# A change to a kernel

A Trainium2 kernel in raw Bass. Each change is traced through the code before it is run; then its result is given, and at the end why.

## The inputs

From the reference program:

~~~python
D_MODEL = 1024
BATCH = 1
SEQ = 256
DEPTH = 2
GRID_W = 64
CTX_LEN = 256
HEAD_DIM = 64
EPS = 1e-6
NEG = -1e30
FOURIER_WIDTH = D_MODEL // 2
FOURIER_GROUPS = 4
FOURIER_GROUP_CH = FOURIER_WIDTH // FOURIER_GROUPS
WIN_Q_HEADS = (D_MODEL // 2) // HEAD_DIM
WIN_KV_HEADS = 2
WIN_RADIUS = 128
WIN_BLOCK = 128
EV_IN_WIDTH = FOURIER_WIDTH + (WIN_Q_HEADS + 2 * WIN_KV_HEADS) * HEAD_DIM
EV_OUT_WIDTH = FOURIER_WIDTH + WIN_Q_HEADS * HEAD_DIM
NA_HEADS = D_MODEL // HEAD_DIM
NA_KH = 8
NA_KW = 16
ROPE_THETA = 10000.0
ROPE_FREQS = HEAD_DIM // 4
D_FF = ((8 * D_MODEL // 3 + 255) // 256) * 256
N_EVEN = (DEPTH + 1) // 2
N_ODD = DEPTH // 2
DEPTH_2 = 1
N_META = 16
D_HY = 512
HY_GROUPS = 8
HY_SHORT = 3
HY_EMB = 33
HY_BANDS = (HY_EMB - 1) // 2
HY_FFN = 64
HY_TARGET = 1e-2
HY_DECAY_HI = 0.3
HY_DECAY_LO = 1.5
D_RG = 1024
RG_HEADS = 8
RG_HEAD_DIM = D_RG // RG_HEADS
RG_CONV = 4
RG_C = 8.0
PEER_HEADS = 8
N_KEYS = 128
N_EXPERTS = N_KEYS * N_KEYS
D_KEY = 256
def setup_inputs(seed=0):
    out = dict(first_inputs(seed))
    for name, value in second_inputs(seed + 1).items():
        if name != "x":
            out[name + "_2"] = value
    return out
def setup_inputs(seed=0):
    import zlib
    import numpy as np
    out = dict(_drawn_inputs(seed))
    spreads = {}
    factors = {'norm1_g': 5.924,
     'norm2_g': 3.662,
     'ev_q_norm': 8.0,
     'ev_k_norm': 8.0,
     'ev_sink': 8.0,
     'od_q_norm': 8.0,
     'od_k_norm': 8.0,
     'od_rel_bias': 8.0,
     'g_final_2': 24.985,
     'b_gate_2': 54.832,
     'hy_freq_2': 37.477,
     'rg_gate_b_2': 200.0,
     'g_ffn_2': 200.0,
     'meta_2': 8.0,
     'g_mix_2': 8.0,
     'hy_conv_b_2': 8.0,
     'hy_w1_2': 2.699,
     'hy_b1_2': 2.699,
     'hy_w2_2': 2.814,
     'hy_b2_2': 3.702,
     'hy_w3_2': 2.704,
     'hy_b3_2': 3.581,
     'rg_conv_b_2': 64.0,
     'rg_gate_w_2': 18.192,
     'rg_lambda_2': 60.672}
    for name, (base, spread) in spreads.items():
        noise = np.random.default_rng([zlib.crc32(name.encode()), seed]).standard_normal(out[name].shape)
        drawn = base * np.exp(spread * noise) if base else spread * noise
        out[name] = __import__('jax').numpy.asarray(drawn.astype(out[name].dtype))
    for name, factor in factors.items():
        out[name] = (out[name] * factor).astype(out[name].dtype)
    return out
~~~

## The kernel

This version passes the check below. Parts that the changes do not touch are left out, as marked.

~~~python
from contextlib import ExitStack
import numpy as np
import concourse.bass as bass
from concourse import mybir
F32 = mybir.dt.float32
F32R = mybir.dt.float32r
U32 = mybir.dt.uint32
ALU = mybir.AluOpType
ACT = mybir.ActivationFunctionType
AX = mybir.AxisListType.X
P = 128
D = 1024
DC = D // P
L = 256
C = 256
T = L + C
QT = L // P
FF = 2816
FC = FF // P
HD = 64
EPS = 1e-6
NEG = -1e30
META = 16
LT = META + L
HY = 512
HC = HY // P
RC = 8
EMB = 33
HF = 64
FQ = 384
TTW = [128, 128, LT - 256]
KEYS = 128
# ... lines 33 to 38 stand in the diff
RING = 6
PARTS = 3
LB = 3
LOWEST = -3.0e38
OWN1 = 3
OWNP = 5
CONDW = 42
GROUP = 2
STREAM = [("ada0a", 16), ("ev_in", 10), ("ada0b", 32), ("ada1a", 16), ("ev_out", 8), ("ffn_gu0", 2 * FC), ("ffn_d0", FC),
          ("od_in", 24), ("ada1b", 32), ("od_out", 8), ("ffn_gu1", 2 * FC), ("ffn_d1", FC),
          ("w_in2a", 16), ("rg_gate0", 2), ("w_in2b", 12), ("w_in2c", 6), ("rg_gate1", 2), ("w_in2d", 10), ("rg_out", 8),
          ("hy_out", 4), ("w_out2", 8), ("wq", 16), ("peer0", AHEAD), ("peerx", EXTRA),
          ("peer", 2 * KEYS - DONE)]
SLOT = {}
_at = 0
for _n, _c in STREAM:
    SLOT[_n] = _at
    _at += _c
NSLOTS = _at
SPLIT = ("ev_in", "ev_out", "ffn_gu0", "ffn_d0", "od_in", "ffn_gu1", "ffn_d1", "w_in2a", "w_in2b", "w_in2c", "w_in2d",
         "wq", "peer0", "peer")
ORD = {}
KIND = []
_n = [0, 0]
for _name, _c in STREAM:
    _k = _name in SPLIT
    ORD[_name] = _n[_k]
    for _i in range(_c):
        KIND.append((_k, _n[_k], _name, _i))
        _n[_k] += 1
HALF = RING // 2
_base = SLOT["peerx"]
KEEP = [(_base + HALF + _i) % RING for _i in range(HALF)]
# ... lines 72 to 81 stand in the diff
    LAST.append(_held[_r][-1] if _r in _held else None)
    _held.setdefault(_r, []).append(_s)
    LOADS.append(len(_held[_r]))
TILES = [("ev_in", 10), ("ev_out", 8), ("ffn_gu0", 2 * FC), ("ffn_d0", 8), ("od_in", 16), ("od_out", 8),
         ("ffn_gu1", 2 * FC), ("ffn_d1", 8), ("w_in2a", 16), ("rg_gate0", 16), ("w_in2b", 12),
         ("w_in2c", 6), ("rg_gate1", 16), ("w_in2d", 10), ("rg_out", 8), ("hy_out", 8), ("w_out2", 8), ("wq", 16), ("peer0", AHEAD)]
TILE = {}
_at = 0
for _n, _c in TILES:
    TILE[_n] = _at
    _at += _c
PARAMS = [("c", 16), ("ada_b", 96), ("n1g", 16), ("n2g", 16), ("gmix", 8), ("gffn", 8), ("qkg", 4),
          ("sink", 8), ("hcw", 36), ("hcb", 12), ("hskip", 4), ("rcw", 64), ("rcb", 16), ("rgb", 32),
          ("rlam", 16), ("bgate", 16), ("hyb", 4)]
MIX = [(_n, _j) for _n in ("w_in2a", "w_in2b", "w_in2c", "w_in2d") for _j in range(dict(TILES)[_n])]
PAR = {}
_at = 0
for _n, _c in PARAMS:
    PAR[_n] = _at
    _at += _c
NPAR = _at
X0 = 0
H0 = 4096
P0 = 12288
SQ0 = 20480
R0 = 26624
# ... lines 108 to 124 left out
XC0, RG0, IG0, TG0, HFW0 = (14144 + 2176 * _i for _i in range(5))
# ... lines 126 to 172 left out
def extra_until(q):
    return 0 if q < 0 else min(EXTRA * DC, DC + (EXTRA - 1) * DC * (q + 1) // EXTRA_HALVES)
# ... lines 175 to 179 left out
def build(nc, t, out):
    with ExitStack() as ctx:
        small_zone = ctx.enter_context(nc.sbuf_tensor("small_zone", [P, NSMALL], F32))
        ring = ctx.enter_context(nc.sbuf_tensor("weight_ring", [P, RING * 1024], F32))
# ... lines 184 to 215 left out
        w_parts = ctx.enter_context(nc.sbuf_tensor("w_parts", [P, PARTS * 2 * 1024], F32R))
# ... lines 217 to 228 left out
        wp = [w_parts[:, r * 2048:(r + 1) * 2048].rearrange("p (h n) -> p h n", h=2) for r in range(PARTS)]
        ap_ = a_parts[:, :].rearrange("p (r h n) -> p r h n", r=3, h=2)
        twins = [ctx.enter_context(nc.psum_tensor(f"banks{2 * i}", [P, 1024], F32)) for i in range(4)]
        bank = [twins[i // 2][:, i % 2 * 512:(i % 2 + 1) * 512] for i in range(8)]
# ... lines 233 to 253 left out
        kept = [ring[:, r * 1024 + j * L:r * 1024 + (j + 1) * L] for r in KEEP for j in range(1024 // L)]
# ... lines 255 to 259 left out
        landed = [sem(f"weights_landed{r}") for r in range(RING)]
# ... lines 261 to 360 left out
        gate_psum = sem("expert_gates_summed")
        gate_copied = sem("expert_gates_copied")
        extra_ready = sem("extra_expert_products_ready")
        extra_gelu = sem("extra_expert_gelu_ready")
        extra_gated = sem("extra_expert_activations_gated")
        fin_hi = sem("input_high_parts")
        seeded = sem("residual_in_sum")
# ... lines 368 to 371 left out
        gate_kept = sem("later_gates_copied")
# ... lines 373 to 379 left out
        ea_ready = sem("expert_activations_ready")
        ev_used = sem("expert_activations_used")
# ... lines 382 to 423 left out
        mask_e = view(MASKE0, QT, T)
        bias = [[view(BIAS0 + (2 * qt + g) * 8 * L, 8, L) for g in range(2)] for qt in range(QT)]
        mask_o = view(MASKO0, QT, L)
        stat = view(ST0, 4, 2 * UNITS)
        QKN = [5, 16]
        CHUNKS = [[(4 + j, T, j // 4, SQ0 + j * T, R0 + j * T) for j in range(5)],
                  [(j, [L, T][j // 8], 2 + j // 8, SQ10 + j % 2 * T, R10 + j % 2 * T) for j in range(16)]]
        def keys_of(l, qt):
            return T if l == 1 or qt < QT else C
        def pairs(l):
            return [(pair, qt) for pair in range(ATT[l]["pairs"]) for qt in range(ATT[l]["qt"])]
        def head(half):
            return slice(64 * half, 64 * half + 64)
        def evacuated(eng, name, count):
            eng.wait_ge(tile_free, TILE[name] + count)
        VBANKS = [[3, 6, 7, 2], [0, 1, 3, 6]]
        def down_blocks(m):
            return min(FC, (FC * (m + 1) - 1) // 8 + 3)
        block = ctx.enter_context(nc.Block())
        @block.sync
        def _(sp):
            def load(s):
                sp.dma_start(slot(s), t["stream"][s, :, :]).then_inc(landed[PLACE[s]], 16)
            for s in range(RING):
                load(s)
# ... lines 449 to 456 stand in the diff
                    return extra_ready, i + 1
                if name in ("ada0a", "ada1a") and KIND[last + 1][0]:
                    return ada_rows, 1 + (name == "ada1a")
                if KIND[last + 1][0]:
                    return tile_free, TILE[name] + dict(TILES)[name]
                return blocks_used, n + 2
            s = RING
            while s < NSLOTS:
                sem_, v = release(s)
                run = 1
                while (s + run < NSLOTS and release(s + run) == (sem_, v + run)
                       and PLACE[s + run] == (PLACE[s] + run) % RING and LAST[s + run] == s + run - RING):
                    run += 1
                if run < 2 * RING or LAST[s] != s - RING:
                    sp.wait_ge(sem_, v)
                    load(s)
                    s += 1
                    continue
                with sp.Fori(0, run // RING) as i:
                    for j in range(RING):
                        sp.wait_ge(sem_, i * RING + (v + j))
                        src = t["stream"][bass.ds(i * RING + (s + j), 1), :, :].rearrange("a p n -> p (a n)")
                        sp.dma_start(slot(s + j), src).then_inc(landed[PLACE[s + j]], 16)
                s += run // RING * RING
            for tt in range(QT):
# ... lines 482 to 485 left out
        def _(pe):
            def weights(s, i=None):
                v = 16 * LOADS[s]
                pe.wait_ge(landed[PLACE[s]], v if i is None else i * 16 + v)
                return slot(s).rearrange("p (k m) -> p k m", k=8)
            def bank_of(n, i=None):
                if n >= LB:
                    pe.wait_ge(tile_free, n - LB + 1 if i is None else i * RING + (n - LB + 1))
                return bank[n % LB]
            def project(name, count, rhs, w, start=0, until=None, normed_by=None):
                s0, n0 = SLOT[name], TILE[name]
                def tile(j, i=None):
                    wb = weights(s0 + j, i)
                    o = bank_of(n0 + j, i)
                    for k in range(DC):
                        if j == 0 and normed_by is not None:
# ... lines 502 to 510 left out
                rounds = count // RING
                if rounds >= 2:
                    with pe.Fori(0, rounds) as i:
                        for j in range(RING):
                            tile(j, i)
                    rest = range(rounds * RING, count)
# ... lines 517 to 520 left out
            def packed(name, tiles, chunks, rhs, w):
                for m in range(tiles):
                    o = bank_of(TILE[name] + m)
                    for k in range(chunks):
                        b = m * chunks + k
                        if b % 8 == 0:
                            wb = weights(SLOT[name] + b // 8)
# ... lines 528 to 531 left out
            def ada(phase, name, b, row, first, last):
                wb = weights(SLOT[name] + b).rearrange("p k m -> p (k m)")
# ... lines 534 to 578 left out
            def project_and_sum(name, rhs, w, k, phase=None):
                for m in range(DC):
                    project(name, DC, rhs, w, m, m + 1)
                    if m == 0 and phase is not None:
# ... lines 583 to 709 left out
            def split_block(n, i=None, parts=None):
                pe.wait_ge(w_lo, n + 1 if i is None else i * RING + (n + 1))
                return (fwp if parts is None else parts)[n % PARTS].rearrange("p h (k m) -> p h k m", k=DC)
            def split_tile(name, j, w, i=None, k_norm=None):
                wb = split_block(ORD[name] + j, i)
                o = bank_of(TILE[name] + j, i)
                for k in range(DC):
                    if k_norm is not None:
# ... lines 718 to 737 left out
            def gate_up(l, w):
                name = f"ffn_gu{l}"
                rounds = 2 * FC // RING
                split_first(name, w, 2 * l + 1)
                for j in range(2, RING):
                    split_tile(name, j, w)
                with pe.Fori(1, rounds) as i:
                    for j in range(RING):
                        split_tile(name, j, w, i)
                for j in range(rounds * RING, 2 * FC):
# ... lines 748 to 822 left out
            def rg_gates(d):
                pe.wait_ge(xc_ready, d + 1)
                name = f"rg_gate{d}"
                for m in range(16):
                    o = bank_of(TILE[name] + m)
                    if m % 8 == 0:
                        wb = weights(SLOT[name] + m // 8)
# ... lines 830 to 967 left out
            for e in range(AHEAD):
                query_tile("peer0", e)
            evacuated(pe, "peer0", AHEAD)
            pe.wait_ge(picks_ready, 1)
            for n, at in enumerate((E1F0, E2F0, GV0)):
                for tt in range(QT):
                    mm = pe.transpose(bank[n][:, tt * P:(tt + 1) * P], view(at, QT, P)[:, tt, :], ident)
                mm.then_inc(picks_t, 1)
            pe.wait_ge(picks_copied, 3)
            one1, one2 = view(OH10, 16, P), second_rows[:, :].rearrange("p (j n) -> p j n", j=16)
            def extra_step(n):
                x, k = divmod(n, DC)
                wb = weights(SLOT["peerx"] + x) if k == 0 else slot(SLOT["peerx"] + x).rearrange("p (k m) -> p k m", k=8)
                if k == 0 and x >= 2:
                    pe.wait_ge(extra_gelu, x - 1)
                mm = pe.matmul(bank[5 + x % 2][:, 0:L], wb[:, k, :], N2[:, k, :], start=(k == 0), stop=(k == DC - 1))
                if k == DC - 1:
                    mm.then_inc(extra_ready, 1)
            def gate_tokens(q):
                h = q % 2
                pe.wait_ge(oh1, (q + 1) * OWN1)
                pe.wait_ge(oh2, q + 1)
                if q >= 2:
                    pe.wait_ge(gate_copied, q - 1)
                for j in range(8):
                    if j == OWN1:
                        pe.wait_ge(oh1_act, q + 1)
                    if j == OWNP:
                        pe.wait_ge(oh1_pool, q + 1)
                    mm = pe.matmul(twins[h][:, j * P:(j + 1) * P], one1[:, 8 * h + j, :], one2[:, 8 * h + j, :],
# ... lines 998 to 1015 stand in the diff
                pe.wait_ge(w_lo, B + b + 1 if i is None else i * RING + (B + b + 1))
                w = wp[(B + b) % PARTS].rearrange("p h (k m) -> p h k m", k=DC)
                for k in range(DC):
                    for n, (hw, hx) in enumerate(TERMS):
                        mm = pe.matmul(bank[e % 3][:, 0:L], w[:, hw, k, :], n2p[:, hx, k, :],
                                       start=(k == 0 and n == 0), stop=(k == DC - 1 and n == 2))
                        if k == 0 and n == 0:
                            mm.then_inc(parts_begun, 1)
                mm.then_inc(eu_ready, 1)
            def spread(e, b, i=None, last=False):
                pe.wait_ge(ea_ready, e + 1 if i is None else i * 3 + (e + 1))
                pe.wait_ge(w_lo, B + b + 1 if i is None else i * RING + (B + b + 1))
                for n in range(4):
                    for m, (ha, hw) in enumerate(TERMS):
                        mm = pe.matmul(acc[n][:, :], ap_[:, e % 3, ha, (n // 2) * P:(n // 2 + 1) * P],
                                       wp[(B + b) % PARTS][:, hw, (n % 2) * 512:(n % 2 + 1) * 512], start=False,
                                       stop=(last and m == 2), skip_group_check=True)
                        if n == 0 and m == 0:
                            mm.then_inc(parts_begun, 1)
                    if last:
                        mm.then_inc(acc_ready, 1)
                if not last:
# ... lines 1038 to 1043 stand in the diff
                spread(e, 2 * e + 2 - DONE)
            with pe.Fori(1, (KEYS - DONE) // 3) as i:
                for e in range(DONE, DONE + 3):
                    up(e + 1, 2 * e + 1 - DONE, i)
                    spread(e, 2 * e + 2 - DONE, i)
            for e in range(DONE + (KEYS - DONE) // 3 * 3, KEYS):
                if e + 1 < KEYS:
                    up(e + 1, 2 * e + 1 - DONE)
                spread(e, min(2 * e + 2, 2 * KEYS - 1) - DONE, last=(e == KEYS - 1))
        @block.scalar
        def _(act):
            links = [0]
            def link(ins):
                links[0] += 1
                ins.then_inc(act_chain, 1)
                act.wait_ge(act_chain, links[0])
            def square(k, c):
                if c == DC - 1:
                    act.activation(stat[:, 3, 0:1], ones[:, 0:1], ACT.Sqrt)
                evacuated(act, BEFORE[k], c + 1)
                if k == 4:
                    act.activation(norms[4]["sq"][:, c, META:LT], HR[:, c, META:LT] if c >= 3 else X[:, c, 0:L],
                                   ACT.Square).then_inc(squares_ready, 1)
                    return
                act.activation(norms[k]["sq"][:, c, :], norms[k]["src"][:, c, :], ACT.Square).then_inc(squares_ready, 1)
            def ada_copy(phase):
# ... lines 1070 to 1073 left out
            def norm(k):
# ... lines 1075 to 1081 left out
                if k == 2:
                    high("od_in", PARTS - 1, begun=False)
                if k == 4:
                    high_mix(1)
                if k == 0:
                    ada_copy(0)
                    for b in range(PARTS - 1):
                        high("ev_in", b)
# ... lines 1090 to 1107 left out
            def project_in(l, name, j, first):
                if l == 0 and j == 0:
                    high(name, PARTS - 1)
# ... lines 1111 to 1118 left out
                if j + PARTS < dict(STREAM)[name]:
                    high(name, j + PARTS)
# ... lines 1121 to 1137 left out
            def attention(l):
                u0 = l * PAIRS
                us = pairs(l)
                for i in range(PAIRS + 2):
                    if l == 0 and i == PAIRS:
                        for b in range(PARTS - 1):
                            high("ev_out", b, None, owp)
# ... lines 1145 to 1160 left out
            def high(name, b, i=None, parts=None, begun=True):
                s, n = SLOT[name] + b, ORD[name] + b
                v = 16 * LOADS[s]
                act.wait_ge(landed[PLACE[s]], v if i is None else i * 16 + v)
                if n >= PARTS and begun:
                    act.wait_ge(parts_begun, n - PARTS + 2 if i is None else i * RING + (n - PARTS + 2))
                parts = fwp if parts is None else parts
                act.activation(parts[n % PARTS][:, 0, :], slot(s), ACT.Copy).then_inc(w_hi, 1)
            def high_mix(b):
                high(*MIX[b], None, mwp)
            def ffn(l, w):
                name = f"ffn_gu{l}"
                for m in range(FC):
# ... lines 1174 to 1177 left out
                    for b in (2 * m + 3, 2 * m + 4):
                        if b < 2 * FC:
                            high(name, b)
                        else:
                            high(f"ffn_d{l}", b - 2 * FC)
                done = PARTS
                for m in range(DC):
                    until = down_blocks(m)
                    for b in range(done, until):
                        high(f"ffn_d{l}", b)
                    done = until
                    if l == 0:
                        if m == DC - 1:
                            for b in range(PARTS - 1):
                                high("od_in", b)
# ... lines 1193 to 1200 left out
            def before_ffn(l):
                for c in range(DC):
                    if l == 0 and c + PARTS - 1 < DC:
                        high("ev_out", c + PARTS - 1, None, owp)
                    if c == DC - 1:
                        for b in range(PARTS - 1):
                            high(f"ffn_gu{l}", b)
                        high(f"ffn_gu{l}", PARTS - 1, begun=False)
# ... lines 1209 to 1242 left out
            for j in range(14, 16):
                high("od_in", j + 5)
                qk_root(1, j)
            high("od_in", 21)
            v_rows_out(0)
            for b in (22, 23):
                high("od_in", b)
# ... lines 1250 to 1335 left out
            for c in range(DC):
                if c == DC - 1:
                    for b in range(PARTS - 1):
                        high("wq", b, None, query_parts["wq"])
                square(5, c)
            norm(5)
            high("wq", PARTS - 1, None, query_parts["wq"])
# ... lines 1343 to 1350 left out
            for j in range(16):
# ... lines 1352 to 1355 left out
                if j < 15:
                    high(name, b, None, query_parts[name])
# ... lines 1358 to 1360 left out
            high("peer0", PARTS - 1, None, query_parts["peer0"])
            gates = view(0, KEYS, L)
            for e in range(AHEAD):
                if e == AHEAD - 2:
# ... lines 1365 to 1368 left out
                act.activation(gates[:, e, :], b[:, 0:L], ACT.Gelu_apprx_tanh).then_inc(tile_free, 1)
                if e + PARTS < AHEAD:
                    high("peer0", e + PARTS, None, query_parts["peer0"])
            for n, at in enumerate((E1T0, E2T0, GT0)):
                act.wait_ge(picks_t, n + 1)
                act.activation(view(at, L), bank[n][:, 0:L], ACT.Copy).then_inc(picks_copied, 1)
            act.wait_ge(picks_copied, 3)
            for src, at in ((E1T0, NE1T0), (GT0, NGT0)):
                act.activation(view(at, L), view(src, L), ACT.Copy, scale=-1.0).then_inc(negated, 1)
            act.wait_ge(negated, 2)
            one1 = view(OH10, 16, P)
            later = view(AHEAD * L, L, KEYS - AHEAD)
            gt, ne1, ngt = view(GT0, L), view(NE1T0, L), view(NGT0, L)
            def first_rows(q):
                if q >= 2:
                    act.wait_ge(gate_psum, q - 1)
                rows = one1[:, 8 * (q % 2) + OWN1:8 * (q % 2) + OWNP, :]
                for m in range(OWNP - OWN1):
                    j = 8 * q + OWN1 + m
                    last = act.activation(rows[:, m, :], iota, ACT.Square, bias=ne1[:, j:j + 1])
                last.then_inc(key_distance, 1)
                act.wait_ge(key_distance, q + 1)
                for m in range(OWNP - OWN1):
                    j = 8 * q + OWN1 + m
                    last = act.activation(rows[:, m, :], rows[:, m, :], ACT.Relu, bias=gt[:, j:j + 1], scale=ngt[:, j:j + 1])
                last.then_inc(oh1_act, 1)
            def gates_out(q):
                act.wait_ge(gate_psum, q + 1)
                act.activation(later[:, 8 * q:8 * q + 8, :],
                               twins[q % 2][:, :].rearrange("p (t e) -> p t e", t=8)[:, :, AHEAD:], ACT.Copy).then_inc(gate_kept, 1)
            def extra(x):
                act.wait_ge(extra_ready, x + 1)
                act.activation(kept[x], bank[5 + x % 2][:, 0:L], ACT.Gelu_apprx_tanh).then_inc(extra_gelu, 1)
            act.wait_ge(w_lo, ORD["peer0"] + AHEAD)
            for q in range(L // 8 + 2):
                if q >= 2:
                    gates_out(q - 2)
                if q < L // 8:
                    first_rows(q)
                for x in range(EXTRA):
                    if extra_until(q - 3) < (x + 1) * DC <= extra_until(q - 2):
                        extra(x)
            act.wait_ge(gate_copied, L // 8)
            s0 = SLOT["peer"]
            def gelu(e, i=None):
                n = e + 1 - DONE
# ... lines 1415 to 1421 stand in the diff
                high("peer", 2 * e + 1 - DONE, None, wp)
                gelu(e)
                high("peer", 2 * e + 2 - DONE, None, wp)
            with act.Fori(1, (KEYS - DONE) // 3) as i:
                for e in range(DONE, DONE + 3):
                    high("peer", 2 * e + 1 - DONE, i, wp)
                    gelu(e, i)
                    high("peer", 2 * e + 2 - DONE, i, wp)
            for e in range(DONE + (KEYS - DONE) // 3 * 3, KEYS):
                if e + 1 < KEYS:
                    high("peer", 2 * e + 1 - DONE, None, wp)
                gelu(e)
                high("peer", min(2 * e + 2, 2 * KEYS - 1) - DONE, None, wp)
            act.activation(stat[:, 3, 0:1], ones[:, 0:1], ACT.Sqrt)
            def final_root(tt):
                act.wait_ge(yvar_ready, tt + 1)
                act.activation(stat[:, 1, tt:tt + 1], stat[:, 1, tt:tt + 1], ACT.Sqrt, bias=small("eps"),
                               scale=1.0 / D).then_inc(ystd_ready, 1)
            for n in range(4):
                act.wait_ge(acc_ready, n + 1)
                act.activation(view(FS0 + 512 * n, 512), bank[4 + n][:, :], ACT.Square, accum_out=stat[:, 0, n:n + 1]).then_inc(ysq_ready, 1)
                if n >= 2:
                    final_root(n - 2)
        @block.vector
        def _(dve):
            links = [0]
            def link(ins):
# ... lines 1449 to 1451 left out
            def ts(o, a, s1, s2, op0, op1=None):
                if op1 is None:
# ... lines 1454 to 1634 left out
            def low(name, b, i=None, parts=None):
                s, n = SLOT[name] + b, ORD[name] + b
                dve.wait_ge(w_hi, n + 1 if i is None else i * RING + (n + 1))
                parts = fwp if parts is None else parts
# ... lines 1639 to 1945 left out
                    dve.tensor_copy(pair_rows(CHF, tt, g), pair_rows(CH, tt, g))
                    last = dve.tensor_copy(pair_rows(CLF, tt, g), pair_rows(CL, tt, g))
                link(last)
                for half, (rank, dst) in enumerate(((CHF0, E1F0), (CLF0, E2F0))):
                    span = slice(2 * g * TOPK, 2 * (g + 1) * TOPK)
                    link(tt_(EQ, view(rank, QT, P)[:, :, span].unsqueeze(3).broadcast_to([P, QT, 2 * TOPK, TOPK]),
                             ranks.unsqueeze(1).unsqueeze(1).broadcast_to([P, QT, 2 * TOPK, TOPK]), ALU.is_equal))
                    for tt in range(QT):
                        e = EQ[:, tt].rearrange("p (j n) k -> p j n k", j=2)
                        key = TIh[:, tt * PH + 2 * g:tt * PH + 2 * g + 2, half, :]
                        last = tt_(e, e, key.unsqueeze(2).broadcast_to([P, 2, TOPK, TOPK]), ALU.mult)
                    link(last)
                    link(dve.tensor_reduce(view(dst, QT, P)[:, :, span], EQ, AX, ALU.add))
            dve.wait_ge(cs_exp, 1)
            GS = view(GM0, NP)
            link(dve.tensor_reduce(GS, GV, AX, ALU.add))
            link(dve.reciprocal(GS, GS))
            tt_(GV, GV, GS.unsqueeze(2).broadcast_to([P, NP, TOPK]), ALU.mult).then_inc(picks_ready, 1)
            dve.wait_ge(picks_copied, 3)
            dve.wait_ge(ks_copied, 8)
            keys = bank[4][:, 0:P]
            dve.tensor_copy(keys, iota).then_inc(psum_iota, 1)
            dve.wait_ge(psum_iota, 1)
            one1, one2 = view(OH10, 16, P), second_rows[:, :].rearrange("p (j n) -> p j n", j=16)
            later = view(AHEAD * L, L, KEYS - AHEAD)
# ... lines 1971 to 1977 stand in the diff
            def rows(i=None):
                def col(v, j, n=1):
                    return v[:, j:j + n] if i is None else v[:, bass.ds(i * 16 + j, n)]
                for g in range(2):
                    if i is not None:
                        dve.wait_ge(gate_psum, i * 2 + (g - 1))
                    tt_(one2[:, 8 * g:8 * g + 8, :], col(e2, 8 * g, 8).unsqueeze(2).broadcast_to([P, 8, P]),
                        keys.unsqueeze(1).broadcast_to([P, 8, P]), ALU.is_equal).then_inc(oh2, 1)
                    for j in range(8 * g, 8 * g + OWN1):
                        ts(one1[:, j, :], keys, col(e1, j), col(gt, j), ALU.is_equal, ALU.mult).then_inc(oh1, 1)
                    if i is not None:
                        gate_ahead(g, i)
            rows()
            with dve.Fori(1, L // 16) as i:
                rows(i)
            for h in range(2):
                gate_ahead(h)
# ... lines 1995 to 2003 stand in the diff
                dve.wait_ge(a_hi, e + 1)
                tt_(ap_[:, e % 3, 1, :], a, ap_[:, e % 3, 0, :].bitcast(F32), ALU.subtract).then_inc(ea_ready, 1)
            def activate(e, i=None):
                p = bank[e % 3][:, 0:L]
                n = e + 1 - DONE
                dve.wait_ge(gelu_ready, n if i is None else i * 3 + n)
                c = e - AHEAD
                g = later[:, :, c:c + 1] if i is None else later[:, :, bass.ds(i * 3 + c, 1)]
                tt_(p.unsqueeze(2), p.unsqueeze(2), g, ALU.mult).then_inc(a_full, 1)
                dve.wait_ge(a_full, n if i is None else i * 3 + n)
                if i is not None:
                    dve.wait_ge(ev_used, i * 3 + (e - 2))
                elif e >= 3:
                    dve.wait_ge(ev_used, e - 2)
                dve.tensor_copy(ap_[:, e % 3, 0, :], p).then_inc(a_hi, 1)
                dve.wait_ge(a_hi, e + 1 if i is None else i * 3 + (e + 1))
                tt_(ap_[:, e % 3, 1, :], p, ap_[:, e % 3, 0, :].bitcast(F32), ALU.subtract).then_inc(ea_ready, 1)
# ... lines 2021 to 2026 stand in the diff
                activate(e)
                low("peer", 2 * e + 2 - DONE, None, wp)
            with dve.Fori(1, (KEYS - DONE) // 3) as i:
                for e in range(DONE, DONE + 3):
                    low("peer", 2 * e + 1 - DONE, i, wp)
                    activate(e, i)
                    low("peer", 2 * e + 2 - DONE, i, wp)
            for e in range(DONE + (KEYS - DONE) // 3 * 3, KEYS):
                if e + 1 < KEYS:
                    low("peer", 2 * e + 1 - DONE, None, wp)
                activate(e)
                low("peer", min(2 * e + 2, 2 * KEYS - 1) - DONE, None, wp)
            dve.wait_ge(gfinal_in, 16)
            y, gf = view(Y0, QT, 2, 512), view(GF0, 2, 512)
            def final_mean(tt):
                dve.wait_ge(ysq_ready, 2 * tt + 2)
                v = stat[:, 1, tt:tt + 1]
                tt_(v, stat[:, 0, 2 * tt:2 * tt + 1], stat[:, 0, 2 * tt + 1:2 * tt + 2], ALU.add).then_inc(yvar_ready, 1)
            def final_rows(tt):
                dve.wait_ge(ystd_ready, tt + 1)
                v = stat[:, 1, tt:tt + 1]
                link(dve.reciprocal(v, v))
                for n in range(2):
                    last = stt(y[:, tt, n, :], bank[4 + 2 * tt + n][:, :], v, gf[:, n, :], ALU.mult, ALU.mult)
                last.then_inc(out_ready, 1)
# ... lines 2052 to 2055 left out
        def _(pool):
# ... lines 2057 to 2116 left out
            def low(name, b):
                s, n = SLOT[name] + b, ORD[name] + b
# ... lines 2119 to 2123 left out
            for b in range(AHEAD):
# ... lines 2125 to 2128 left out
            def stage(slot, j, i=None):
                w = 8 - OWNP
                for n, at in enumerate((E1T0, GT0)):
                    v = view(at, L + 16)
                    last = pool.tensor_copy(staged[:, slot, n, 0:w], v[:, j:j + w] if i is None else v[:, bass.ds(i * 16 + j, w)])
                last.then_inc(keys_staged, 1)
            def first_rows(g):
                for n in range(8 - OWNP):
                    last = pool.tensor_scalar(one1[:, 8 * g + OWNP + n, :], iota, staged[:, g, 0, n:n + 1],
                                              staged[:, g, 1, n:n + 1], ALU.is_equal, ALU.mult)
                last.then_inc(oh1_pool, 1)
            stage(0, OWNP)
            for g in range(2):
                pool.wait_ge(keys_staged, g + 1)
                if g:
                    pool.wait_ge(oh1_pool, g)
                stage(1 - g, 8 * g + 8 + OWNP)
                first_rows(g)
            with pool.Fori(1, L // 16) as i:
                for g in range(2):
                    pool.wait_ge(gate_psum, i * 2 + (g - 1))
                    pool.wait_ge(keys_staged, i * 2 + (g + 1))
                    pool.wait_ge(oh1_pool, i * 2 + g)
                    stage(1 - g, 8 * g + 8 + OWNP, i)
                    first_rows(g)
            pool.wait_ge(extra_gelu, EXTRA)
# ... lines 2155 to 2160 stand in the diff
            pool.dma_start(view(GF0, D), t["g_final"].rearrange("(a n) -> a n", a=1).broadcast_to([P, D])).then_inc(gfinal_in, 16)
def tables():
    f = np.float32
    smalls = np.zeros((P, NSM), f)
    smalls[:, SM["ident"]:SM["ident"] + P] = np.eye(P)
    smalls[:, SM["ones"]:SM["ones"] + P] = 1
    smalls[:, SM["eps"]] = EPS
    smalls[:, SM["block"]:SM["block"] + P] = np.kron(np.eye(2), np.ones((64, 64)))
    perm = np.zeros((P, P), f)
    for m in range(P):
        if m % 32 < 16:
            perm[m + 16, m] = -1
        else:
            perm[m - 16, m] = 1
    smalls[:, SM["perm"]:SM["perm"] + P] = perm
    smalls[:, SM["iota"]:SM["iota"] + P] = np.arange(P)
    smalls[:, SM["iota16"]:SM["iota16"] + 16] = np.arange(16)
    smalls[::32, SM["strip"]:SM["strip"] + 4] = np.eye(4)
    smalls[:, SM["pick"]:SM["pick"] + 12] = (np.arange(P) % 32)[:, None] == np.arange(12)
    tok = np.arange(L)
    inv = np.power(f(10000.0), -np.arange(16, dtype=f) / f(16)).astype(f)
    ang = np.concatenate([(tok // 64).astype(f)[:, None] * inv, (tok % 64).astype(f)[:, None] * inv], 1)
    cos, sin = np.ones((P, T), f), np.zeros((P, T), f)
    for m in range(P):
        a = ang[:, (m % 64) // 32 * 16 + m % 16].astype(np.float64)
        cos[m, :L], sin[m, :L] = np.cos(a), np.sin(a)
# ... lines 2187 to 2189 left out
    chan = np.concatenate([np.cos(c) * scale, np.sin(c) * scale], 1)
    toks = np.stack([np.cos(n), -np.sin(n)]).reshape(2, 2, P, L).transpose(2, 0, 1, 3).reshape(P, -1)
    dft_even = np.concatenate([chan, toks], 1).astype(f)
# ... lines 2193 to 2216 left out
    z = np.concatenate([tt[:, None], np.cos(bw), -np.sin(bw)], 1)
    return dict(smalls=smalls, rope_cos=cos, rope_sin=sin, dft_even=dft_even, mask_even=mask_even,
                mask_odd=np.ascontiguousarray(mask_odd), dft_cos=rows(np.cos(a), FQ), dft_sin=rows(np.sin(a), FQ),
                idft_cos=rows(((np.cos(a) * wf) / N).T, LT), idft_sin=rows(((np.sin(a) * wf) / N).T, LT),
                decay=np.concatenate([rows(dec, HY), rows(decb, HY)], 1), hyena_z=z.T.astype(f))
def tiled(w):
    k, m = w.shape[0] // P, w.shape[1] // P
    return packed8(w.reshape(k, P, m, P).transpose(2, 0, 1, 3).reshape(m * k, P, P))
def packed8(parts):
    return np.ascontiguousarray(parts.reshape(-1, 8, P, P).transpose(0, 2, 1, 3)).reshape(-1, P, 8 * P)
def by_token(w):
    return np.ascontiguousarray(w.reshape(4, 2, P, 2, 512).transpose(3, 0, 2, 1, 4)).reshape(-1, P, 8 * P)
def woven(a, b):
    return np.stack([a, b], 1).reshape(-1, P, 8 * P)
def layout(x):
    pair = np.concatenate([np.arange(64) + 64 * h for j in range(4) for h in (j, j + 4)])
    ev_in, ev_out = x["ev_w_in"][0], x["ev_w_out"][0]
    od_in = x["od_w_in"][0]
    ev_in = np.concatenate([ev_in[:, :512], ev_in[:, 512 + pair], ev_in[:, 1024:]], 1)
    ev_out = np.concatenate([ev_out[:512], ev_out[512 + pair]], 0)
    u = np.ascontiguousarray(x["peer_u_2"][0].reshape(KEYS, KEYS, DC, P).transpose(1, 3, 2, 0)).reshape(KEYS, P, D)
    v = x["peer_v_2"][0].reshape(KEYS, KEYS, D).transpose(1, 0, 2)
    parts = {
        "ev_in": tiled(ev_in), "ev_out": tiled(ev_out),
        "od_in": np.concatenate([tiled(od_in[:, :2 * D]), by_token(od_in[:, 2 * D:])], 0), "od_out": tiled(x["od_w_out"][0]),
        "hy_out": tiled(x["hy_out_2"][0]),
# ... lines 2243 to 2249 stand in the diff
    parts["w_in2a"], parts["w_in2b"], parts["w_in2c"], parts["w_in2d"] = w2[:16], w2[16:28], w2[28:34], w2[34:]
    gates = packed8(x["rg_gate_w_2"][0].reshape(32, P, P))
    parts["rg_gate0"], parts["rg_gate1"] = gates[:2], gates[2:]
    for l in range(2):
        ada = x["ada_w"][l].reshape(DC, P, 6, 1024).transpose(2, 0, 1, 3).reshape(48, P, 1024)
        parts[f"ada{l}a"], parts[f"ada{l}b"] = ada[:16], ada[16:]
        parts[f"ffn_gu{l}"] = woven(tiled(x["ffn_w_gate"][l]), tiled(x["ffn_w_up"][l]))
        parts[f"ffn_d{l}"] = tiled(x["ffn_w_down"][l])
    stream = np.empty((NSLOTS, P, 1024), np.float32)
    for name, count in STREAM:
        assert parts[name].shape[0] == count, (name, parts[name].shape)
        stream[SLOT[name]:SLOT[name] + count] = parts.pop(name)
    def cols(a):
        a = np.asarray(a)
        return a.reshape(-1, P).T
    def twice(a):
        return np.concatenate([a, a])[:, None]
    def pad(a):
        return np.concatenate([a, np.zeros(P - HF, np.float32)])[:, None]
    vals = {
        "c": np.stack([x["c"][0].reshape(DC, P).T, x["c_ctx"].reshape(DC, P).T], 2).reshape(P, 16),
        "ada_b": cols(x["ada_b"]), "n1g": cols(x["norm1_g"]), "n2g": cols(x["norm2_g"]),
        "gmix": cols(x["g_mix_2"]), "gffn": cols(x["g_ffn_2"]),
        "qkg": np.concatenate([twice(x[n][0]) for n in ("ev_q_norm", "ev_k_norm", "od_q_norm", "od_k_norm")], 1),
        "sink": np.broadcast_to(x["ev_sink"], (P, 8)),
        "hcw": cols(x["hy_conv_w_2"]), "hcb": cols(x["hy_conv_b_2"]), "hskip": cols(x["hy_skip_2"]),
        "rcw": cols(x["rg_conv_w_2"]), "rcb": cols(x["rg_conv_b_2"]), "rgb": cols(x["rg_gate_b_2"]),
        "rlam": cols(x["rg_lambda_2"]), "bgate": cols(x["b_gate_2"]),
        "hyb": np.concatenate([pad(x["hy_b1_2"][0]), pad(x["hy_freq_2"][0, 0]), pad(x["hy_b2_2"][0]), pad(x["hy_freq_2"][0, 1])], 1),
    }
    params = np.concatenate([vals[n] for n, _ in PARAMS], 1)
# ... lines 2281 to 2285 left out
    return dict(
        stream=stream, params=params, xT=x["x"][0].T, ctxT=x["ctx"][0].T, metaT=x["meta_2"].T, rel_bias=rb,
        hy_w1=x["hy_w1_2"][0], hy_w2=x["hy_w2_2"][0],
        hy_w3=np.concatenate([x["hy_w3_2"][0], x["hy_b3_2"]], 0),
# ... lines 2290 to 2306 left out
~~~

## The check

Each version is built for the chip and then run in the instruction-level simulator with its race detector on. The run must end, and the outputs must be finite and agree with the reference within bounds. A version can fail by a data race, a semaphore race, a deadlock, NaN or inf, wrong values, a read of memory that it has not written, or a refusal by the build. The simulator fills memory that was never written with NaN and refuses most reads of bytes that still belong to an earlier tile.

## Change 1, to the kernel above

~~~diff
--- before.py
+++ after.py
@@ -33,6 +33,7 @@
 AHEAD = 37
 EXTRA = 12
 DONE = AHEAD + EXTRA
+FIRST = 6
 EXTRA_HALVES = 28
 PH = 8
 TOPK = 16
@@ -72,10 +73,10 @@
 PLACE, LOADS, LAST = [], [], []
 _held = {}
 for _s, (_k, _o, _name, _i) in enumerate(KIND):
-    if _name == "peerx" or _name == "peer" and _i < EXTRA:
+    if _name == "peerx" or _name == "peer" and _i < FIRST + EXTRA:
         _r = (_base + _i % HALF) % RING
     elif _name == "peer":
-        _r = (_base + HALF + _i - EXTRA) % RING
+        _r = (_base + HALF + _i - FIRST - EXTRA) % RING
     else:
         _r = _s % RING
     PLACE.append(_r)
@@ -449,8 +450,8 @@
             def release(s):
                 last = LAST[s]
                 split, n, name, i = KIND[last]
-                if KIND[s][2] == "peer" and EXTRA <= KIND[s][3] < EXTRA + HALF:
-                    return ea_ready, (KIND[s][3] - EXTRA + 1) * (1024 // L)
+                if KIND[s][2] == "peer" and FIRST + EXTRA <= KIND[s][3] < FIRST + EXTRA + HALF:
+                    return ea_ready, FIRST + (KIND[s][3] - FIRST - EXTRA + 1) * (1024 // L)
                 if split:
                     return w_lo, n + 1
                 if name == "peerx":
@@ -998,18 +999,26 @@
                                    start=True, stop=True)
                 mm.then_inc(gate_psum, 1)
             pe.wait_ge(ks_copied, 8)
-            for q in range(L // 8):
-                for n in range(extra_until(q - 1), extra_until(q)):
-                    extra_step(n)
-                gate_tokens(q)
-            pe.wait_ge(extra_gelu, EXTRA)
             acc = [bank[4 + n] for n in range(4)]
-            for n in range(4):
+            def seed(n):
                 for j in range(4):
                     c, tt = (n % 2) * 4 + j, n // 2
                     mm = pe.matmul(acc[n][:, j * P:(j + 1) * P], HR[:, c, META + tt * P:META + (tt + 1) * P], ident,
                                    start=(j == 0), stop=False, skip_group_check=True)
-            mm.then_inc(seeded, 1)
+                mm.then_inc(seeded, 1)
+            for q in range(L // 8):
+                for n in range(extra_until(q - 1), extra_until(q)):
+                    extra_step(n)
+                if q == L // 8 - 3:
+                    seed(3)
+                if q == L // 8 - 2:
+                    pe.wait_ge(extra_gelu, EXTRA - 1)
+                    seed(1)
+                if q == L // 8 - 1:
+                    pe.wait_ge(extra_gelu, EXTRA)
+                    seed(2)
+                gate_tokens(q)
+            seed(0)
             pe.wait_ge(gate_copied, L // 8)
             B = ORD["peer"]
             def up(e, b, i=None):
@@ -1038,6 +1047,7 @@
                     mm.then_inc(ev_used, 1)
             for e in range(DONE):
                 spread(e, e)
+            pe.wait_ge(gate_kept, L // 8)
             up(DONE, DONE)
             for e in range(DONE, DONE + 3):
                 up(e + 1, 2 * e + 1 - DONE)
@@ -1415,7 +1425,7 @@
                 act.wait_ge(eu_ready, n if i is None else i * 3 + n)
                 b = bank[e % 3][:, 0:L]
                 act.activation(b, b, ACT.Gelu_apprx_tanh).then_inc(gelu_ready, 1)
-            act.wait_ge(seeded, 1)
+            act.wait_ge(seeded, 4)
             for b in range(DONE + 1):
                 high("peer", b, None, wp)
             for e in range(DONE, DONE + 3):
@@ -1971,7 +1981,10 @@
             e1, e2, gt = view(E1T0, L), view(E2T0, L), view(GT0, L)
             gates = view(0, KEYS, L)
             def gate_ahead(h, i=None):
-                dve.wait_ge(gate_kept, L // 8 - 1 + h if i is None else i * 2 + (h - 1))
+                if i is None and h == 1:
+                    dve.wait_ge(gate_psum, L // 8)
+                else:
+                    dve.wait_ge(gate_kept, L // 8 - 1 + h if i is None else i * 2 + (h - 1))
                 a = (gates[:, 0:AHEAD, L - 16 + 8 * h:L - 8 + 8 * h] if i is None
                      else gates[:, 0:AHEAD, bass.ds(i * 16 + (8 * h - 16), 8)]).rearrange("p e t -> p t e")
                 tt_(a, twins[h][:, :].rearrange("p (t e) -> p t e", t=8)[:, :, 0:AHEAD], a, ALU.mult).then_inc(gate_copied, 1)
@@ -1995,9 +2008,12 @@
             dve.wait_ge(gate_copied, L // 8)
             s0 = SLOT["peer"]
             def gated(e):
-                a = kept[e] if e < EXTRA else gates[:, e - EXTRA, :]
-                if e < EXTRA:
-                    dve.wait_ge(extra_gated, e + 1)
+                x = e - FIRST
+                if 0 <= x < EXTRA:
+                    a = kept[x]
+                    dve.wait_ge(extra_gated, x + 1)
+                else:
+                    a = gates[:, e if x < 0 else e - EXTRA, :]
                 if e >= 3:
                     dve.wait_ge(ev_used, e - 2)
                 dve.tensor_copy(ap_[:, e % 3, 0, :], a).then_inc(a_hi, 1)
@@ -2021,6 +2037,7 @@
             for e in range(DONE):
                 low("peer", e, None, wp)
                 gated(e)
+            dve.wait_ge(gate_kept, L // 8)
             low("peer", DONE, None, wp)
             for e in range(DONE, DONE + 3):
                 low("peer", 2 * e + 1 - DONE, None, wp)
@@ -2155,6 +2172,8 @@
             pool.wait_ge(gate_kept, L // 8)
             later = view(AHEAD * L, L, KEYS - AHEAD)
             for x in range(EXTRA):
+                if x:
+                    pool.wait_ge(ev_used, x)
                 a = kept[x].unsqueeze(2)
                 pool.tensor_tensor(a, a, later[:, :, x:x + 1], ALU.mult).then_inc(extra_gated, 1)
             pool.wait_ge(ea_ready, KEYS)
@@ -2243,7 +2262,7 @@
         "rg_out": tiled(x["rg_out_2"][0]), "w_out2": tiled(x["w_out_2"][0]), "wq": tiled(x["peer_wq_2"][0]),
         "peer0": u[:AHEAD],
         "peerx": u[AHEAD:DONE],
-        "peer": np.concatenate([v[AHEAD:DONE], v[:AHEAD], u[DONE:DONE + 1], woven(u[DONE + 1:], v[DONE:-1]), v[-1:]], 0),
+        "peer": np.concatenate([v[:FIRST], v[AHEAD:DONE], v[FIRST:AHEAD], u[DONE:DONE + 1], woven(u[DONE + 1:], v[DONE:-1]), v[-1:]], 0),
     }
     w2 = x["w_in_2"][0]
     w2 = tiled(np.concatenate([w2[:, 1536:3584], w2[:, :1536], w2[:, 3584:]], 1))
~~~

### Trace

1. Hunks in order.
 - `FIRST = 6` is new.
 - `PLACE` now uses `FIRST + EXTRA` = 18 as its boundary.
 - `release` for peer blocks 18 to 20 waits on `ea_ready` plus `FIRST`.
 - PE: the seeds of `acc` (banks 4 to 7) are split, moved into the gate loop, and `seeded` rises four times.
 - PE: `gate_kept` wait before `up(DONE)`.
 - ACT: `seeded` 4.
 - DVE: the last `gate_ahead(1)` waits on `gate_psum` 32 instead of `gate_kept` 32.
 - DVE: `gated` is reordered; a `gate_kept` wait stands after the `gated` loop.
 - Pool: waits on `ev_used` before x ≥ 1.
 - Host: "peer" order v[:6], v[37:49], v[6:37].

2. Ring placement. With base b, peerx has 12 blocks on b+0..2, and peer 0 to 17 continue there, since 12 % 3 = 0. Peer 18, 19, 20 go to b+3, b+4, b+5, which are `KEEP[0..2]`; peer 21 goes to b+0, last held by peer 15 = 21−6. The tail 21..206 has 186 blocks = 31 rounds of 6, so the `Fori` in sync covers it exactly, and each slot gains one load per trip, which matches `i * 16 + v`. The placement is consistent.

3. Does a DMA overwrite `kept` too early? `KEEP[0]` holds kept[0..3], read in `gated(6..9)`. `release` for peer 18 gives 6 + 1*4 = 10, and `ea_ready` 10 follows the subtract of e = 9. Peer 19 gives 14 and peer 20 gives 18, after e = 17. Pool's product on the same bytes precedes through `extra_gated`. Closed.

4. Order of activations. e = 0..5 reads gates 0..5 with v[:6]; e = 6..17 reads kept[0..11] with v[37:49]; e = 18..48 reads gates 6..36 with v[6:37]. The count is 6 + 12 + 31 = 49 = DONE, and host order agrees.

5. Can Pool and PE lock? Pool x waits `ev_used` x, which is spread x−1. `gated(6+x)` needs `extra_gated` x+1. For x = 11: 11 spreads need `gated(10)`, needing `extra_gated` 5, needing `ev_used` 4. The chain always descends. Sync at peer 18 waits for e = 9, while blocks below 18 were issued earlier; peer 20 waits for e = 17, whose `low(17)` uses a block already loaded. No cycle.

6. Seeds. `seed(3)` at q = 29 writes bank 7, which the printed gate phase does not use (twins are banks 0 to 3, keys bank 4, extras 5 and 6); `ks_copied` 8 was already awaited. `seed(1)` at q = 30 writes bank 5, used by even x, the last being x = 10; `extra_gelu` 11 covers it. `seed(2)` writes bank 6 after 12. `extra_until(27)` is min(96, 8+88) = 96, so all extra steps are issued by q = 27. ACT does extra(11) in its trip q = 29, needing only `gate_psum` 28, so PE at q = 31 is not blocked.

7. Is bank 4 still read as `keys` when `seed(0)` writes it? `gate_tokens(31)` waits `oh1` 96 and `oh2` 32, the last DVE reads of `keys`. PE takes those waits before `seed(0)`. Closed. Each seed begins with `start=(j == 0)` in its own bank, and the Trainium skill's PSUM page says this clears that bank only, so the other sums survive. `mm.then_inc(seeded, 1)` runs in four calls, matching ACT's 4.

8. What did the removed `gate_kept` wait order? First, PE reuse of the twins: `up` writes bank e % 3, and e = 50 lands on bank 2, which ACT's `gates_out(31)` reads. The new `pe.wait_ge(gate_kept, L // 8)` precedes `up(49)`, so this closes. Second, ACT's write to `later`: DVE's first `activate` follows the new DVE wait, and Pool waits `gate_kept` 32 itself. Closed.

9. It also kept two engines off the same PSUM banks. ACT: `act.wait_ge(gate_psum, q + 1)` with q = 31, then reads `twins[1][...][:, :, AHEAD:]`. DVE: `dve.wait_ge(gate_psum, L // 8)`, i.e. 32, then reads `twins[1][...][:, :, 0:AHEAD]`. `twins[1]` is banks 2 and 3, all 128 partitions. Does anything order them?
 - DVE's previous step is `gate_ahead(0)`, which waits `gate_kept` 31, ACT's q = 30 copy. That says nothing about copy 31.
 - ACT's `gate_copied` 32 wait comes after `gates_out(31)`, so it does not put DVE first.
 - Both start on the same increment of `gate_psum`. Neither waits for the other.

10. Is read against read harmless? The columns are disjoint (0..36 and 37..127 of each token's row), but four tokens share each 2 KiB bank. The Trainium skill's PSUM page states that ScalarE and VectorE on one bank and quadrant at once raise a collision, reads against reads included and disjoint columns too, with wrong data returned. The earlier trips stay apart: in `Fori`, `gate_ahead(1, i)` waits `gate_kept` 2i, ACT's copy of that very q = 2i−1. Only the last one loses the ordering. An ordinary overlap test over bytes would see no write here; the collision concerns the bank, and it exists only if the checker counts two reads.

11. Other new accesses: no new operand types; Pool stays in SBUF; DVE's product has one PSUM input. `ev_used` and `seeded` only count up, from PE alone, so no semaphore race is visible.

12. Forecast. Ring, order, seeds and waits all close. One fault remains: the unordered reads of banks 2 and 3 by ACT and DVE after `gate_psum` 32, likely to overlap since both become ready together. Values would be right if reads were allowed to share a bank, so the remaining doubt is whether the check counts a read-read bank conflict. By the rule as stated it is a bank conflict, and it would be met before any output is compared.

Verdict before the run: it fails with a data race (chance of passing: 44 in 100).

### Result

The version failed with a data race.

~~~text
PsumBankConflict: PSUM bank conflict (core 0): Activation READ(banks2) and the earlier DVE READ(banks2) both use PSUM bank 2, partitions 0-31, and nothing orders them: the earlier instruction is DVE instruction #1654 and engine Activation is only synchronized with DVE instructions through #1652.
Prior Instruction I-15254 : DVE TensorTensor wait:S[expert_gates_summed]>=32 out=[dt.float32@main_zone_set+248:[[32768, 128], [1, 8], [256, 37]]] in=[dt.float32@banks2_set:[[1024, 128], [128, 8], [1, 37]], dt.float32@main_zone_set+248:[[32768, 128], [1, 8], [256, 37]]] op=AluOpType.mult  update:S[expert_gates_copied]++1
Current Instruction I-12316 : ACT Activation wait:S[expert_gates_summed]>=32 out=[dt.float32@main_zone_set+32040:[[32768, 128], [1, 728]]] in=[dt.float32@banks2_set+37:[[1024, 128], [128, 8], [1, 91]], 0, 1, 0] func=ActivationFunctionType.Copy  update:S[later_gates_copied]++1
~~~

## Trying a fix

Steps 9 and 10 found this fault. DVE #1654 is the last `gate_ahead(1)`, ACT I-12316 is `gates_out(31)`; both wait `expert_gates_summed` 32 and read bank 2. ACT knows DVE only through #1652. One side must wait; making ACT wait keeps DVE's early start.

~~~diff
--- before.py
+++ after.py
@@ -1405,4 +1405,6 @@
             def gates_out(q):
                 act.wait_ge(gate_psum, q + 1)
+                if q == L // 8 - 1:
+                    act.wait_ge(gate_copied, L // 8)
                 act.activation(later[:, 8 * q:8 * q + 8, :],
                                twins[q % 2][:, :].rearrange("p (t e) -> p t e", t=8)[:, :, AHEAD:], ACT.Copy).then_inc(gate_kept, 1)
~~~

ACT's last copy now follows DVE's 32nd `gate_copied`, so banks 2 and 3 have one reader at a time. DVE's `gate_ahead(0)` needs only `gate_kept` 31, and `gate_ahead(1)` only `gate_psum` 32, so no cycle forms; ACT has served every extra block before. Pool, PE and DVE still wait for `gate_kept` 32 afterwards. The remaining risk is a second fault in the moved seeds or the ring, hidden by the first. Chance of passing: 86 in 100.

The patched version passed the check.

The patched version passed, so no bank conflict remains in that run, and neither the moved seeds nor the ring showed a second fault; it was not run on a chip. The patch cures the fault: ACT's last copy follows DVE's last product. It gives up starting that copy on `gate_psum` 32 alone, so Pool's first product, which waits for `gate_kept` 32, also follows DVE. All of the change stays.

## Why change 1 failed

Before the change, the same line gave `gate_kept` L // 8 - 1 + 1 = 32, so DVE read `twins[1]` after ACT's copy of it. The rule that decides the case is on the Trainium skill's PSUM page: two reads of one bank and quadrant count, disjoint columns included. A run on a chip would go wrong if the reads overlap: that page reports an error and mostly wrong data for them.

The trace in hindsight. The forecast was right. Steps 9 and 10 decided it, and the run settles step 12's doubt, "whether the check counts a read-read bank conflict": it does.

One slip: step 1 says the seeds are "moved into the gate loop", but only `seed(3)`, `seed(1)` and `seed(2)` are; `seed(0)` follows the loop, as step 7 uses. Step 10 says of the collision that "it exists only if the checker counts two reads"; that holds for the report alone, since on the chip overlapping reads collide whatever a checker counts. Step 6's claim on bank 7 rests on the printed gate phase alone. The counts 186, 96 and 10, 14, 18 in steps 2, 3, 6 and 7 recount correctly. The patched version passed with the new seeds, ring order and waits in place, which agrees with step 12's finding of one fault.

To carry over. When a wait that made one engine read a PSUM bank after another engine's read is swapped for the producer's semaphore, check whether the two readers, ScalarE and VectorE here, are still ordered where they share a bank and a 32-partition quadrant, even if they read disjoint columns.
